# RMSNorm with SiLU: a small preliminary write to the output ahead of the block loads

A Trainium2 kernel in Tile, reviewed for correctness before it was run.

## The reference

~~~python
import numpy as np
def setup_inputs():
    batch, seq_len, hidden = 8, 1024, 2048
    return {
        "x": np.random.randn(batch, seq_len, hidden).astype(np.float32),
        "gamma": np.random.randn(hidden).astype(np.float32),
        "eps": np.float32(1e-5),
    }
def reference(x: np.ndarray, gamma: np.ndarray, eps: np.float32) -> np.ndarray:
    rms = np.sqrt(np.mean(x ** 2, axis=-1, keepdims=True) + eps)
    out = gamma * x / rms
    return (out * (1 / (1 + np.exp(-out)))).astype(np.float32)
import numpy as _np_drawn
_drawn = setup_inputs
def setup_inputs():
    _np_drawn.random.seed(199216027)
    return _drawn()
~~~

## The kernel before

This version passed the check below.

~~~python
from contextlib import ExitStack
import concourse.bass as bass
import concourse.tile as tile
from concourse import bass_utils, mybir
from concourse._compat import with_exitstack
ACT = mybir.ActivationFunctionType
ALU = mybir.AluOpType
@with_exitstack
def kernel_body(
    ctx: ExitStack,
    tc: tile.TileContext,
    x: bass.AP,
    gamma: bass.AP,
    eps: bass.AP,
    out: bass.AP,
):
    nc = tc.nc
    P = nc.NUM_PARTITIONS
    f32 = mybir.dt.float32
    x2 = x.flatten_outer_dims()
    o2 = out.flatten_outer_dims()
    n, d = x2.shape
    J = 4
    BUFS = 6
    nblk = n // (P * J)
    xb = x2.rearrange("(b p j) d -> b p (j d)", p=P, j=J)
    ob = o2.rearrange("(b p j) d -> b p (j d)", p=P, j=J)
    singles = ctx.enter_context(tc.tile_pool(name="singles", bufs=1))
    pool = ctx.enter_context(tc.tile_pool(name="pool", bufs=BUFS))
    small = ctx.enter_context(tc.tile_pool(name="small", bufs=2))
    psum = ctx.enter_context(tc.tile_pool(name="psum", bufs=1, space=bass.MemoryType.PSUM))
    Q = 4
    w = d // Q
    g = singles.tile([P, d], f32)
    eps_t = singles.tile([P, 1], f32)
    ones = singles.tile([P, P], f32)
    junk_a = psum.tile([P, d], f32, name="junk_a")
    junk_v = psum.tile([P, d], f32, name="junk_v")
    blocks, sss, rmss, rstds = {}, {}, {}, {}
    def load(b):
        xt = pool.tile([P, J * d], f32, name="xt")
        nc.scalar.dma_start(out=xt, in_=xb[b])
        blocks[b] = xt
    def row(b, j):
        return blocks[b][:, j * d:(j + 1) * d]
    def squares_scalar(b, loads=()):
        sss[b] = small.tile([P, J], f32, name="ss")
        for j in range(share(b)):
            nc.scalar.activation(out=junk_a, in_=row(b, j), func=ACT.Square,
                                 accum_out=sss[b][:, j:j + 1])
            if j == 0:
                for s in loads:
                    load(s)
    def squares_vector(b):
        for j in range(share(b), J):
            nc.vector.tensor_tensor_reduce(
                out=junk_v, in0=row(b, j), in1=row(b, j), scale=1.0, scalar=0.0,
                op0=ALU.mult, op1=ALU.add, accum_out=sss[b][:, j:j + 1])
    def share(b):
        return 1 if 4 <= b <= 12 and b % 2 == 0 else 2
    def root(b):
        rms = small.tile([P, J], f32, name="rms")
        nc.scalar.activation(out=rms, in_=sss.pop(b), func=ACT.Sqrt, scale=1.0 / d, bias=eps_t)
        rmss[b] = rms
    def invert(b):
        rstd = small.tile([P, J], f32, name="rstd")
        nc.vector.reciprocal(out=rstd, in_=rmss.pop(b))
        rstds[b] = rstd
    def multiply(b):
        for j in range(J):
            nc.vector.scalar_tensor_tensor(out=row(b, j), in0=row(b, j), scalar=rstds[b][:, j:j + 1],
                                           in1=g, op0=ALU.mult, op1=ALU.mult)
    def silu(b):
        for h in range(0, J, 2):
            cols = slice(h * d, (h + 2) * d)
            nc.scalar.activation(out=blocks[b][:, cols], in_=blocks[b][:, cols], func=ACT.Silu)
        store(b)
    def store(b):
        nc.sync.dma_start(out=ob[b], in_=blocks[b])
    with tc.manual_schedule():
        for b in range(BUFS):
            load(b)
        nc.vector.memset(ones, 1.0)
        nc.vector.memset(eps_t, float(eps))
        nc.scalar.activation(out=junk_a[:, 0:1], in_=ones[:, 0:1], func=ACT.Square)
        nc.sync.dma_start(out=g[0:1, :], in_=bass.AP(tensor=gamma.tensor, offset=gamma.offset, ap=[[d, 1], [1, d]]))
        for c in range(Q):
            cols = slice(c * w, (c + 1) * w)
            nc.tensor.matmul(junk_v[:, cols], ones[0:1, :], g[0:1, cols], start=True, stop=True)
        nc.vector.tensor_copy(out=g, in_=junk_v)
        last = nblk - 1
        SOON = 3
        squares_scalar(0)
        squares_vector(0)
        root(0)
        invert(0)
        for b in range(last):
            loads = [b + 3] if BUFS <= b + 3 < nblk else []
            if b < SOON:
                multiply(b)
                squares_scalar(b + 1, loads)
                silu(b)
                squares_vector(b + 1)
                root(b + 1)
            elif b < last - 1:
                squares_scalar(b + 1, loads)
                squares_vector(b + 1)
                root(b + 1)
                multiply(b)
                silu(b)
            else:
                multiply(b)
                squares_scalar(b + 1)
                silu(b)
                squares_vector(b + 1)
                root(b + 1)
            if b + 1 < last:
                invert(b + 1)
        for j in range(J):
            if j == J // 2:
                invert(last)
            nc.vector.tensor_mul(out=row(last, j), in0=row(last, j), in1=g)
        for j in range(J):
            nc.scalar.activation(out=row(last, j), in_=row(last, j), func=ACT.Silu,
                                 scale=rstds[last][:, j:j + 1])
        store(last)
_INS = ['x', 'gamma', 'eps']
_OUTS = [((8, 1024, 2048), 'float32')]
_NUMBERS = {'eps': 9.999999747378752e-06}
def kernel(**inputs):
    import numpy as _np
    import concourse.bacc as _bacc
    import concourse.tile as _tile
    from concourse import mybir as _mybir
    from concourse.bass_utils import run_bass_kernel_spmd as _run
    nc = _bacc.Bacc("TRN2", target_bir_lowering=False, num_devices=1)
    arrays, args = {}, []
    for name in _INS:
        if name in _NUMBERS:
            args.append(_NUMBERS[name])
            continue
        a = _np.ascontiguousarray(inputs[name])
        if a.dtype.kind in "iu":
            a = a.astype(_np.int64)
        arrays[f"in_{name}_dram"] = a
        args.append(nc.dram_tensor(f"in_{name}_dram", a.shape, _mybir.dt.from_np(a.dtype), kind="ExternalInput").ap())
    for i, (shape, dtype) in enumerate(_OUTS):
        dt = _mybir.dt.from_np(_np.dtype(dtype))
        args.append(nc.dram_tensor(f"out_{i}_dram", shape, dt, kind="ExternalOutput").ap())
    with _tile.TileContext(nc) as tc:
        kernel_body(tc, *args)
    r = _run(nc, [arrays], core_ids=[0])
    got = tuple(r.results[0][f"out_{i}_dram"] for i in range(len(_OUTS)))
    return got[0]
~~~

## The change

The kernel streams sixteen 4 MiB blocks through six SBUF slots, normalises each row, multiplies by gamma, applies SiLU and stores the result. This version issues one tiny DMA ahead of the first load, writing the framework's zero constant to the first element of each partition's run in output block 0. The write changes what is first on the DMA path, and the full store of block 0 later replaces those bytes. The arithmetic, tiles and schedule stay as they were.

~~~diff
--- before.py
+++ after.py
@@ -77,8 +77,10 @@
         store(b)
     def store(b):
         nc.sync.dma_start(out=ob[b], in_=blocks[b])
     with tc.manual_schedule():
+        zero = nc.const_aps.tensor(0.0, [P, 1], f32)
+        nc.scalar.dma_start(out=ob[0][:, 0:1], in_=zero)
         for b in range(BUFS):
             load(b)
         nc.vector.memset(ones, 1.0)
         nc.vector.memset(eps_t, float(eps))
~~~

## The check

The check is the build for the chip, then a run in the instruction-level simulator with its race detector on. The run must end, and the outputs must be finite and agree with the reference within bounds. The ways it can end:

A. it passes
B. a data race: two accesses to the same memory (SBUF, PSUM or DRAM) that nothing orders, a PSUM bank conflict among them
C. a semaphore race: a wait that different increments can meet, or an increment or clear that is not ordered with a wait and can change what the wait sees
D. deadlock or hang: instructions wait on each other for ever, whether the build finds the cycle, the simulator stops, or the run times out
E. NaN or inf turns up in an output or on the way
F. wrong values: finite, but they differ from the reference by more than the check allows
G. a read of memory that was never written or still holds another tile's data, or an access out of bounds
H. the build refuses the kernel: no space, an operand or instruction that the hardware rules do not allow, or a check of the builder such as low-precision accumulation
I. the chip stops the program with an error

## The review, before the run

The change adds two lines. Everything else passed before, so the risk lies in the new DMA's two operands and in what its presence shifts.

**Output DRAM, block 0: the place that deserves the least trust.** Two DMAs now write the same bytes. The first is `nc.scalar.dma_start(out=ob[0][:, 0:1], in_=zero)`. The second is `nc.sync.dma_start(out=ob[b], in_=blocks[b])` with b = 0. They come from different queues, ACT and SP.

- The overlap is 128 words, at element offsets p·8192. If the zero landed last, 128 outputs would be wrong.
- `store(0)` follows `silu(0)` on ACT, and ACT issued the zero write earlier. Issue is not completion. The Trainium skill's page "DMA: Bandwidth & Descriptors" says only the full semaphore count shows that data has landed.
- A real wait is therefore needed. The framework records write-after-write dependencies for each instruction. Both destinations are views of one `out` tensor, so an overlap test on that tensor gives `store(0)` a wait on the zero DMA.
- A second ordering probably exists. There are eight hardware-DMA clocks. Before `store(0)` come the zero write, six loads and the gamma load, which is eight DMAs. If clocks are handed out in rotation, `store(0)` is the ninth and reuses the zero write's clock. If so, `store(0)` likely also waits for the earlier DMA to have finished.
- In time the two are far apart. Block 0 needs a 4 MiB load, squares, a root, a multiply and SiLU before its store, while the zero write is a roughly 2 µs transfer.
- The remaining doubt is whether external DRAM tensors are tracked as tiles are. If they are not, and the clocks do not coincide, the race detector might report it.

**Source constant.** `nc.const_aps.tensor(0.0, [P, 1], f32)` is not a pool tile, so no slot or release applies to it. The framework should fill its constants before the body starts. Nothing in the kernel writes this one, so there is no write-after-read hazard.

**Shape and layout.** `xb` and `ob` are "(b p j) d -> b p (j d)". `ob[0][:, 0:1]` is therefore [[8192, 128], [1, 1]] in DRAM, against [128, 1] in SBUF. Both sides are f32, so there is no cast and the ACT queue may issue it. The innermost run is a single element with step 1. It makes 128 four-byte descriptors, slow but legal. A strict builder check on scattered DMAs is a small risk.

**DMA order and deadlock.** Under `manual_schedule` each new wait points to an earlier instruction. The zero write waits for nothing in the loop. `load(6)`, issued at b = 3, needs the slot freed by `store(0)`, which was issued at b = 0. The later loads follow the same pattern, block b+3 after the store of block b−3. Moving every later DMA one place along the rotation adds no backward edge.

**Space.** SBUF is unchanged: 6 × 32 KiB for `xt`, 8 KiB for `g`, 0.5 KiB for `ones` and small tiles, about 201 KiB of roughly 208 usable. PSUM is unchanged: `junk_a` and `junk_v` take four banks each, eight in all.

**PSUM order.** Safe and untouched. Four 512-column matmuls write `junk_v`, `tensor_copy` reads it into `g`, and then `tensor_tensor_reduce` reuses it as scratch on the same engine. The framework tracks all of these.

**Small tiles.** Safe and untouched. `ss`, `rms` and `rstd` have two slots each, and `sss.pop`, `rmss.pop` and `invert` keep at most two blocks live.

**Other stores.** Blocks 1 to 15 do not overlap the zero write. Each output element is still written by a full store, block 0 included.

**Numerics.** Unchanged. The zero is finite and is overwritten, and nothing reads `out` back.

Chances: A 76%, B 13%, C 1%, D 1%, E 0.5%, F 1%, G 1.5%, H 5.5%, I 0.5%.

Forecast: A

## The result

The version was refused by the build.

~~~text
ValueError: Your last dimension for out_0_dram ap.ap=[[8192, 128]] isn't contiguous! This results in O(n) DMAs for 1 element each. Fix or silence with `dma_start(..., allow_slow_non_contiguous=True)` or `with nc.allow_non_contiguous_dma(reason=...)`, which add [1, 1] padding
  line 153, in kernel: kernel_body(tc, *args)
  line 82, in kernel_body: nc.scalar.dma_start(out=ob[0][:, 0:1], in_=zero)
~~~

## The repair

A later version passed the same check. Against the failing version:

~~~diff
--- before.py
+++ after.py
@@ -79,7 +79,7 @@
         nc.sync.dma_start(out=ob[b], in_=blocks[b])
     with tc.manual_schedule():
         zero = nc.const_aps.tensor(0.0, [P, 1], f32)
-        nc.scalar.dma_start(out=ob[0][:, 0:1], in_=zero)
+        nc.scalar.dma_start(out=ob[0][:, 0:1], in_=zero, allow_slow_non_contiguous=True)
         for b in range(BUFS):
             load(b)
         nc.vector.memset(ones, 1.0)
~~~

## Why

The refused line is `nc.scalar.dma_start(out=ob[0][:, 0:1], in_=zero)`. The tool stopped there while `kernel_body` was being traced, so no instruction of the kernel ran.

The numbers in the message follow from the views. `ob` is `o2.rearrange("(b p j) d -> b p (j d)", p=P, j=J)` with P = 128, J = 4 and d = 2048. A partition's run is J·d = 8192 contiguous floats, and neighbouring partitions start 8192 elements apart. `ob[0]` is therefore 128 rows with step 8192, each holding 8192 elements with step 1.

The slice `[:, 0:1]` cuts the inner dimension to one element. The message prints the pattern as `ap.ap=[[8192, 128]]`, so the size-1 dimension is gone from what the builder examined. The last dimension left is the partition walk, with step 8192, and it is not contiguous. The builder refused this pattern because the caller had not accepted it, and the message names the two ways to do so: `allow_slow_non_contiguous=True` or `nc.allow_non_contiguous_dma(reason=...)`.

The other DRAM transfers do not meet this rule. `xb[b]` and `ob[b]` as whole blocks end in 8192 elements with step 1. The gamma load spells out `ap=[[d, 1], [1, d]]`, which ends in 2048 elements with step 1.

The repair is one argument, `allow_slow_non_contiguous=True`, on the same call. By the message, it adds `[1, 1]` padding, so that the pattern again ends in a step-1 dimension. It does not move different bytes: there are still 128 separate elements of four bytes, 8192 elements apart. In that sense it silences the check. What the check objects to is the cost of O(n) one-element transfers, not the values, so accepting the cost is a legitimate answer for a transfer this small.

The later version passed the whole check with no other line changed. That clears the rest of the added code: the constant `zero` as source, and the second write of the same 128 elements by `store(0)`, drew no objection from the simulator or its race detector.

The evidence does not settle what orders the two writes. It could be a dependency recorded on the output tensor, a reused DMA semaphore, or both. It also does not show what the small write costs in time, or what it was for.

## On a chip

Of the steps shown, only the builder objected, and nothing reached a chip. The Trainium skill's page "DMA: Bandwidth & Descriptors" says a strided last dimension lowers to one descriptor per element and that transfers under 512 B make the DMA engine do a read-modify-write, so the harm indicated is slowness. With 128 elements the count is far below that page's limit of 65,535 descriptors per engine, and the repaired version gave right results in the simulator; no chip run is shown.

## The review in hindsight

The review forecast A and gave H 5.5%. It went wrong at "The innermost run is a single element with step 1. It makes 128 four-byte descriptors, slow but legal." It had just written the pattern as [[8192, 128], [1, 1]] and assumed that the builder would judge that form. It also gave too little weight to the chance that slowness is a reason to refuse.

The next sentence, "A strict builder check on scattered DMAs is a small risk", names the true cause and then leaves it.

The code did give a warning. A `0:1` slice of a view whose rows are J·d = 8192 apart leaves no run longer than one element. The call carries no waiver, and no other DRAM transfer in the kernel has this shape. The skill page the review relied on for completion order also advises rearranging a non-contiguous last dimension. It does not say that the builder refuses one, so the code and page supported a larger share for H rather than certainty.

Most of the attention went to the double write of block 0. The review expected it to be ordered, and the repaired version's pass agrees.

## What to carry to other kernels

When a change adds a DMA on a one-column slice of a DRAM tensor, write the access pattern down and drop its size-1 dimensions. If the last dimension left has a step other than 1, this builder may refuse the call, as it did here, unless it carries `allow_slow_non_contiguous=True` or stands under `nc.allow_non_contiguous_dma`. Treat "slow but legal" as a claim to check against the builder, because a refusal comes before any question of ordering or values. Waive the rule only where the element count is small, as here with 128.
